# A change to a kernel

A Trainium2 kernel in raw Bass. Each change is traced through the code before it is run; then its result is given, and at the end why.

## The inputs

From the reference program:

~~~python
D_MODEL = 1024
BATCH = 1
SEQ = 256
DEPTH = 2
GRID_W = 64
CTX_LEN = 256
N_MIXERS = 2
N_A = (DEPTH + 1) // 2
N_B = DEPTH // 2
MLA_HEADS = 8
QK_NOPE = 128
QK_ROPE = 64
V_DIM = 128
QK_DIM = QK_NOPE + QK_ROPE
Q_LORA = 384
KV_LORA = 256
ROPE_THETA = 10000.0
Q_BLOCK = 128
GM_CHUNK = 128
GM_GROUPS = 8
GM_HALF = 2 * D_MODEL
GM_GROUP_DIM = GM_HALF // GM_GROUPS
FFN_HIDDEN = 4 * D_MODEL
N_MOD = 6
EPS = 1e-6
REL_BUCKETS = 32
REL_MAX_EXACT = 16
REL_MAX_DIST = 128
ATTN_HEADS = 8
GLA_HEADS = 4
GLA_DK = 64
GLA_DV = 128
GLA_RANK = 16
GLA_TAU = 16.0
GLA_CHUNK = 64
SWA_HEADS = ATTN_HEADS
SWA_KV_HEADS = 2
SWA_DH = 64
SWA_WINDOW = 128
MOBA_HEADS = ATTN_HEADS
MOBA_KV_HEADS = 2
MOBA_DH = 128
MOBA_BLOCK = 256
MOBA_TOPK = 3
MOBA_Q_CHUNK = 32
A_WIDTH = GLA_HEADS * GLA_DV
B_WIDTH = SWA_HEADS * SWA_DH
C_WIDTH = MOBA_HEADS * MOBA_DH
EVEN_WIDTH = A_WIDTH + B_WIDTH
EVEN_COLS = 2832
ODD_SPLITS = (C_WIDTH, MOBA_KV_HEADS * MOBA_DH, MOBA_KV_HEADS * MOBA_DH, C_WIDTH)
def setup_inputs(seed=0):
    out = dict(first_inputs(seed))
    for name, value in second_inputs(seed + 1).items():
        if name != "x":
            out[name + "_2"] = value
    return out
def setup_inputs(seed=0):
    import zlib
    import numpy as np
    out = dict(_drawn_inputs(seed))
    spreads = {}
    factors = {'ctx': 2.887,
     'norm_mix_g': 2.79,
     'mla_q_a_norm': 8.0,
     'mla_kv_a_norm': 8.0,
     'mla_q_norm': 8.0,
     'mla_k_norm': 8.0,
     'gm_ln_g': 4.91,
     'gm_ln_b': 8.0,
     'gm_bs': 4.926,
     'norm_gain_2': 3.822,
     'final_gain_2': 2.902,
     'rel_bias_2': 3.108,
     'gla_b_up_2': 3.451,
     'gla_norm_gain_2': 8.0,
     'swa_sinks_2': 8.0}
    for name, (base, spread) in spreads.items():
        noise = np.random.default_rng([zlib.crc32(name.encode()), seed]).standard_normal(out[name].shape)
        drawn = base * np.exp(spread * noise) if base else spread * noise
        out[name] = __import__('jax').numpy.asarray(drawn.astype(out[name].dtype))
    for name, factor in factors.items():
        out[name] = (out[name] * factor).astype(out[name].dtype)
    return out
~~~

## The kernel

This version passes the check below. Parts that the changes do not touch are left out, as marked.

~~~python
import numpy as np
from contextlib import ExitStack
import concourse.bass as bass
from concourse import mybir
P = 128
D = 1024
KT = D // P
S = 256
CTX = 256
SC = S + CTX
H = 8
Q_LORA, KV_LORA, ROPE = 384, 256, 64
FFN = 4096
GM = 2048
CW = 1024
RING = 4
ADA_FIRST = 16
QK = 192
TAU = 16.0
EPS = 1e-6
NEG = -1e30
MASKW = 384
ADA_MODS = 10
STAGES = [
# ... lines 25 to 33 left out
    def __init__(self):
        self.chunk0, self.group0 = {}, {}
        self.after_chunk, self.after_group = [], []
        steps = 0
        for name, ends in STAGES:
            self.chunk0[name] = len(self.after_chunk)
            self.group0[name] = len(self.after_group)
            for n in ends:
                self.after_group += [steps + i + 1 for i in range(n)]
                steps += max(1, n)
                self.after_chunk.append(steps)
        self.chunks, self.groups = len(self.after_chunk), len(self.after_group)
SPLITS = [
# ... lines 47 to 50 left out
def written(i):
    base = split_base()
    return i + 1 - sum(32 for name in ("ffn0_hid", "ffn1_hid") if i > base[name])
def split_base():
    base, n = {}, 0
    for name, k in SPLITS:
        base[name] = n
        n += k
    return base
VECS = [
# ... lines 61 to 65 left out
def vec_offsets():
    at, n = {}, 0
    for name, k in VECS:
        at[name] = (n, n + k)
        n += k
    return at, n
def build_program(nc, vecs, consts, gm_rows, rel_ext, x_in, ctx_in, ada, weights,
                  gm_ws, gla_w_up, out):
    fp32, fp32r = mybir.dt.float32, mybir.dt.float32r
    ALU, ACT, AX = mybir.AluOpType, mybir.ActivationFunctionType, mybir.AxisListType
# ... lines 76 to 81 left out
    scratch = nc.dram_tensor("bias_by_distance", (16, MASKW), fp32, kind="Internal").ap()
    hold = ExitStack()
    with hold:
        def sb(name, shape, dt=fp32, stack=hold):
            return stack.enter_context(nc.sbuf_tensor(name, shape, dt))
        def sem(name):
            return hold.enter_context(nc.semaphore(name))
# ... lines 89 to 97 left out
        mod_in = sb("mod_in", [P, 2 * KT, 2])
        mods = sb("mods", [P, ADA_MODS, KT])
        gain = sb("gain", [P, 5, KT])
        act_hi = sb("act_hi", [P, KT, S], fp32r)
        act_lo = sb("act_lo", [P, KT, S], fp32r)
        tile_f32 = sb("tile_f32", [P, 4, S])
        sq = sb("sq", [P, KT, S])
        std = sb("std", [P, SC])
        rstd = sb("rstd", [P, SC])
        square_sum = sb("square_sum", [P, 2, S])
        eps = sb("eps", [P, 1])
        ones = sb("ones", [P, P])
        mean = sb("mean", [P, P])
        small = sb("small", [P, 96])
        with ExitStack() as mla:
            with ExitStack() as first:
                in_hi = sb("mla_in_hi", [P, KT, SC], fp32r, first)
                in_lo = sb("mla_in_lo", [P, KT, SC], fp32r, first)
            kn = sb("kn", [P, H, SC], fp32, mla)
# ... lines 117 to 119 left out
                sq_ctx = sb("sq_ctx", [P, KT, CTX], fp32, first)
# ... lines 121 to 194 left out
        bank = [hold.enter_context(nc.psum_tensor(f"bank{i}", [P, 512], fp32)) for i in range(8)]
        def V(name, a=0, n=None):
            lo, hi = vec_at[name]
            return vec[:, lo + a:hi if n is None else lo + a + n]
        ws_sum = sq[:, 0:4, :].rearrange("p a (b c) -> p (a b) c", c=P)
        bs_all = sq[:, 4:8, :].rearrange("p a (b c) -> p (a b) c", c=P)
        def squares_before(norm):
            return 0 if norm == 0 else 8 * (norm + 1)
        def ada_end(m):
            return KT * (m + 1) if m < 4 else KT * (m // 2 * 2 + 2)
        def sq_k(h):
            return sq[:, 2 * (h % 4):2 * (h % 4) + 2, :].rearrange("p a b -> p (a b)")
# ... lines 207 to 209 left out
        def one_column(j):
            return const[:, P + 7 - j:P + 15 - j]
# ... lines 212 to 222 left out
        setup = sem("setup")
        squared, square_sums, sums_ready, std_ready = (
            sem(n) for n in ("squared", "square_sums", "sums_ready", "std_ready"))
# ... lines 226 to 233 left out
            def __init__(self, name):
                (self.scores, self.logits, self.negmax, self.probs, self.normed, self.turned,
                 self.turned_read, self.values) = (
                    sem(f"{name}_{n}") for n in ("scores", "logits", "negmax", "probs", "normed",
                                                 "turned", "turned_read", "values"))
# ... lines 239 to 253 left out
        def at(value, it, per_body):
            return value if it is None else value + it * per_body
        ONES, IDS, MEAN = 1, 2, 3
        @block.sync
        def _(sp):
            def load_weights(c, it=None):
                slot = c % RING
                if it is not None or c >= RING:
                    sp.wait_ge(weight_lo, at(c - RING + 1, it, 8))
                row = c if it is None else ds(c + it * 8, 1)
                src = weights[row] if it is None else weights[row].rearrange("o p n -> (o p) n")
                sp.dma_start(raw[:, slot, :], src).then_inc(raw_in[slot], 16)
            def load_ada(a, it=None):
                slot = a % RING
                if it is not None or a >= RING:
                    sp.wait_ge(ada_used, at(a - RING + 1, it, 4))
                else:
                    sp.wait_ge(first_used, ADA_FIRST - RING + 1 + a)
                a += ADA_FIRST
                src = ada[a] if it is None else ada[ds(a + it * 4, 1)].rearrange("o p n -> (o p) n")
                sp.dma_start(ada_raw[:, slot, :], src).then_inc(ada_in[slot], 16)
# ... lines 275 to 321 left out
        def _(pe):
            def split_product(dst, w, a, start, stop, weights_move=False):
                if weights_move:
                    w, a = a, w
                pe.matmul(dst, w[0], a[0], start=start, stop=False)
                pe.matmul(dst, w[0], a[1], start=False, stop=False)
                return pe.matmul(dst, w[1], a[0], start=False, stop=stop)
            def weight(c, col, width):
                slot = c % RING
                return w_hi[:, slot, col:col + width], w_lo[:, slot, col:col + width]
            def project(name, k_tiles, a, width=S, tiles=KT, locals_=None, it=None, per=0, a_wait=None):
                c0, n0 = chunk0[name], group0[name]
                for i in (range(len(dict(STAGES)[name])) if locals_ is None else locals_):
                    pe.wait_ge(weight_lo, at(c0 + i + 1, it, 8))
                    for t in range(tiles):
                        g, k = divmod(i * tiles + t, k_tiles)
                        n = n0 + g
                        if k == 0 and n >= 2:
                            pe.wait_ge(evacuated, at(n - 1, it, per))
                        if g == 0 and a_wait is not None:
                            pe.wait_ge(split_lo, a_wait(k))
                        last = split_product(bank[n % 2][:, 0:width], weight(c0 + i, t * P, P), a(k),
                                             k == 0, k == k_tiles - 1)
                        if k == k_tiles - 1 or t == tiles - 1:
                            last.then_inc(matmul_steps, 1)
                    yield i
            def run(stage):
                for _ in stage:
                    pass
            def project_tokens(name, chunks, banks, a, k_chunk, width, it=None, groups=(), a_wait=None):
                c0 = chunk0[name]
                k_all = k_chunk * len(chunks)
                for x_, i in enumerate(chunks):
                    pe.wait_ge(weight_lo, at(c0 + i + 1, it, 8))
                    for tt in range(2):
                        if x_ == 0:
                            pe.wait_ge(evacuated, groups[tt])
                        for kk in range(k_chunk):
                            k = x_ * k_chunk + kk
                            if tt == 0 and a_wait is not None:
                                pe.wait_ge(split_lo, a_wait(k))
                            hi, lo = a(k)
                            last = split_product(
                                bank[banks[tt]][:, 0:width], weight(c0 + i, kk * width, width),
                                (hi[:, tt * P:(tt + 1) * P], lo[:, tt * P:(tt + 1) * P]),
                                k == 0, k == k_all - 1, weights_move=True)
                        if tt == 1 or x_ == len(chunks) - 1:
                            last.then_inc(matmul_steps, 1)
            def act(k):
                return act_hi[:, k, :], act_lo[:, k, :]
            def sum_squares(norm):
                pe.wait_ge(square_sums, (norm + (norm > 0) + 1) * (KT - 2))
                pe.matmul(bank[4][:, 0:S], mean[:], square_sum[:, 0, :], start=True, stop=False)
                pe.wait_ge(squared, squares_before(norm) + KT)
                pe.matmul(bank[4][:, 0:S], mean[:], sq[:, KT - 1, :], start=False, stop=True).then_inc(sums_ready, 1)
            def modulation_column(m, o):
                return pe.matmul(bank[7][:, (m % 2) * KT + o:(m % 2) * KT + o + 1],
                                 ada_acc[:, m % 2, o * P:(o + 1) * P], ones[:, 0:1], start=True, stop=True)
            def modulation_columns(mods_):
                for m in mods_:
                    pe.wait_ge(ada_used, ada_end(m))
                    if m >= 1:
                        pe.wait_ge(mods_ready, m)
                    for o in range(KT):
                        last = modulation_column(m, o)
                    last.then_inc(ada_cols, 1)
            def first_columns(m):
                pe.wait_ge(rows_ready, m + 1)
                for o in range(m * KT, (m + 1) * KT):
                    last = pe.matmul(bank[7][:, 2 * o:2 * o + 2], mod_rows[:, o * P:(o + 1) * P],
                                     ident[0:2, 0:2], start=True, stop=True)
                last.then_inc(first_cols, 1)
            pe.wait_ge(small_in, 32)
            pe.wait_ge(silu_ready, 2)
            for o in range(ADA_FIRST):
# ... lines 397 to 399 left out
                    last = pe.matmul(bank[2 * m + half][0:2, :], silu_c[:, k, :],
                                     ada_raw[:, o % RING, half * 512:(half + 1) * 512],
                                     start=k == 0, stop=k == KT - 1)
                last.then_inc(first_used, 1)
                if o == 11:
                    first_columns(0)
            pe.wait_ge(setup, MEAN)
            sum_squares(0)
            first_columns(1)
            stage = project("q_a", 8, lambda k: (in_hi[:, k, CTX:SC], in_lo[:, k, CTX:SC]),
                            a_wait=lambda k: k + 1)
            next(stage)
            pe.wait_ge(square_sums, 2 * (KT - 2))
            pe.matmul(bank[5][:, 0:CTX], mean[:], square_sum[:, 1, :], start=True, stop=False)
            pe.wait_ge(squared, 2 * KT)
            pe.matmul(bank[5][:, 0:CTX], mean[:], sq_ctx[:, KT - 1, :], start=False, stop=True).then_inc(sums_ready, 1)
            run(stage)
            stage = project("kv_a", 8, lambda k: (in_hi[:, k, :], in_lo[:, k, :]), width=SC,
                            a_wait=lambda k: KT + k + 1)
            next(stage)
            pe.wait_ge(evacuated, group0["q_a"] + 3)
            for k in range(3):
                last = pe.matmul(bank[4][:, 0:S], ones[:], sq[:, k, :], start=k == 0, stop=k == 2)
            last.then_inc(lora_sums, 1)
            run(stage)
            pe.wait_ge(evacuated, group0["kv_a"] + 3)
# ... lines 426 to 429 left out
            def query_sums(i):
                pe.wait_ge(q_squared, i + 1)
                n, col, sel = (1, i, ones[:, 0:1]) if i < H else (2, H + 2 * (i - H), const[:, P + 16:P + 18])
                for qt in range(2):
                    at_ = qt * 2 * H + col
                    last = pe.matmul(bank[6][:, at_:at_ + n], sq[:, i % 8, qt * P:(qt + 1) * P], sel,
                                     start=True, stop=True)
                last.then_inc(q_sums, 1)
            stage = project("q_b", 3, lambda k: (cq_hi[:, k, :], cq_lo[:, k, :]), tiles=6,
                            a_wait=lambda k: split0["cq"] + k + 1)
            for i in stage:
                if i > 0:
# ... lines 442 to 447 left out
            run(project("kv_b_k", 2, lambda k: (ckv_hi[:, k, :], ckv_lo[:, k, :]), width=SC,
                        a_wait=lambda k: split0["ckv"] + 4))
            pe.wait_ge(rope_in, 16)
            for p_ in range(4):
# ... lines 452 to 454 left out
            pe.wait_ge(pe_gained, 5)
            pe.matmul(bank[3][:, 0:S], rot, kpe[:, CTX:SC], start=True, stop=True).then_inc(rotated, 1)
            for h in range(H):
                pe.wait_ge(k_squared, h + 1)
# ... lines 459 to 471 left out
            def key_spread(h):
                if h < 2:
                    pe.wait_ge(evacuated, group0["kv_b_v"] + 8)
                else:
                    pe.wait_ge(k_ready, h - 1)
                pe.matmul(bank[h % 2][:], ident[0:H, h:h + 1].to_broadcast([H, P]), rstd[0:H, :],
                          start=True, stop=True).then_inc(k_spread, 1)
            def latent_scores(u):
                h, qt = divmod(u, 2)
                r = slice((h % 2) * ROPE, (h % 2 + 1) * ROPE)
                tok = slice(qt * P, (qt + 1) * P)
                pe.wait_ge(k_ready, h + 1)
                if u >= 2:
                    pe.wait_ge(latent.probs, u - 1)
                pe.matmul(bank[4 + u % 2][:], qn[:, h, tok], kn[:, h, :], start=True, stop=False)
                pe.matmul(bank[4 + u % 2][:], qr[r, h // 2, tok], kr[r, h // 2, :],
                          start=False, stop=True).then_inc(latent.scores, 1)
            def latent_turn(u):
                pe.wait_ge(latent.normed, u + 1)
                if u < 2:
                    pe.wait_ge(mods_ready, 2)
                else:
                    pe.wait_ge(latent.turned_read, u - 1)
                for kt in range(4):
                    last = pe.transpose(bank[6 + u % 2][:, kt * P:(kt + 1) * P],
                                        p_mla[:, u % 2, kt * P:(kt + 1) * P], ident)
                last.then_inc(latent.turned, 1)
            def latent_values(h):
                pe.wait_ge(latent.turned_read, 2 * h + 2)
                if h >= 2:
                    pe.wait_ge(split_src, split0["mla_o"] + h - 1)
                for kt in range(4):
                    last = pe.matmul(bank[2 + h % 2][:, 0:S], v_mla[:, kt, h * P:(h + 1) * P],
                                     pt_mla[:, h % 2, kt, :], start=kt == 0, stop=kt == 3)
                last.then_inc(latent.values, 1)
            modulation_columns([1])
            pe.wait_ge(k_rstd, 1)
            key_spread(0)
            key_spread(1)
            pe.wait_ge(q_ready, 1)
            latent_scores(0)
            latent_scores(1)
            for u in range(2 * H):
                if u % 2 == 0 and u // 2 + 2 < H:
                    key_spread(u // 2 + 2)
                if u + 2 < 2 * H:
                    latent_scores(u + 2)
                latent_turn(u)
                if u % 2 == 0 and u > 0:
                    latent_values(u // 2 - 1)
            latent_values(H - 1)
            modulation_columns([2])
            run(project("mla_out", 8, act, a_wait=lambda k: split0["mla_o"] + k + 1))
            pe.wait_ge(table_in, 48)
            for t in range(2):
                pe.matmul(bank[5 + t][0:H, 0:MASKW], rel[:], onehot[:, t, :],
                          start=True, stop=True).then_inc(table_sums, 1)
            sum_squares(1)
            modulation_columns([3])
            def turn_biases(part):
                if part == 0:
                    pe.wait_ge(table_skewed, 16)
                for i in (2 * part, 2 * part + 1):
                    pe.matmul(bank[5 + i % 2][:], anti[:], bias[:, 2 * i:2 * i + 2, :],
                              start=True, stop=True).then_inc(bias_turned, 1)
            def ffn(up, down_, split, norm, mods_up, mods_down):
                hidden = split0[split + "_hid"]
                with pe.Fori(0, 4) as it:
                    run(project(up, 8, act, locals_=range(8), it=it, per=8,
                                a_wait=lambda k: split0[split + "_in"] + k + 1))
                modulation_columns(mods_up)
                with pe.Fori(0, 4) as it:
                    run(project(down_, 32, lambda k: (hid_hi[:, k, :], hid_lo[:, k, :]),
                                locals_=range(8), it=it, per=2, a_wait=lambda k: hidden + k + 1))
                sum_squares(norm)
                modulation_columns(mods_down)
                turn_biases(norm - 2)
            ffn("ffn0_up", "ffn0_down", "ffn0", 2, [4, 5], [6, 7])
            with pe.Fori(0, 2) as it:
                for b in range(2):
                    n = group0["gm_v"] + 2 * b
                    project_tokens("gm_v", range(4 * b, 4 * b + 4), (3 - 2 * b - 1, 3 - 2 * b), act, 2, 512,
                                   it=it, groups=(at(n - 2, it, 4), at(n - 2, it, 4)),
                                   a_wait=(lambda k: split0["gm_in"] + k + 1) if b == 0 else None)
            pe.wait_ge(gm_in, 32)
            pe.wait_ge(mods_ready, 8)
# ... lines 558 to 575 left out
            with pe.Fori(0, 2) as it:
                run(project("gm_out", 16, lambda k: (s_hi[:, k, :], s_lo[:, k, :]), locals_=range(8),
                            it=it, per=4, a_wait=lambda k: split0["gm_s"] + k + 1))
            sum_squares(3)
            turn_biases(1)
            ffn("ffn1_up", "ffn1_down", "ffn1", 4, [], [])
            def scores(att_, heads, u):
                h, qt = divmod(u, 2)
                q, k_, _ = heads(h)
                if u >= 2:
                    pe.wait_ge(att_.logits, u - 1)
                pe.matmul(bank[4 + u % 2][:, 0:(qt + 1) * P], q[:, qt * P:(qt + 1) * P],
                          k_[:, 0:(qt + 1) * P], start=True, stop=True).then_inc(att_.scores, 1)
            def turn(att_, u, src):
                pe.wait_ge(att_.normed, u + 1)
                if u >= 2:
                    pe.wait_ge(att_.turned_read, u - 1)
                for kt in range(u % 2 + 1):
                    last = pe.transpose(bank[6 + u % 2][:, kt * P:(kt + 1) * P],
                                        src[:, u % 2, kt * P:(kt + 1) * P], ident)
                last.then_inc(att_.turned, 1)
            def values(att_, heads, h, turned, part, slot, bank_free):
                pe.wait_ge(att_.turned_read, 2 * h + 2)
                pe.wait_ge(split_src, written(bank_free - 1))
                v = heads(h)[2]
                for qt in range(2):
                    for kt in range(qt + 1):
                        last = pe.matmul(bank[2 + slot % 2][part, qt * P:(qt + 1) * P], v(kt),
                                         turned[:, (2 * h + qt) % 4, kt, :], start=kt == 0, stop=kt == qt)
                last.then_inc(att_.values, 1)
            def even_in(k):
                return split0["even_in"] + k + 1
# ... lines 608 to 629 left out
            def pair(h):
                return slice((h % 2) * 64, (h % 2 + 1) * 64)
# ... lines 632 to 665 left out
            def window_heads(h):
                r = pair(h)
                return bq[r, h // 2, :], bk[r, :], lambda kt: bv_tok[:, kt, (h % 2) * 64:(h % 2 + 1) * 64]
            def attention(att_, heads, probs, turned, part, paired, i0):
                scores(att_, heads, 0)
                scores(att_, heads, 1)
                for u in range(2 * H):
                    if u + 2 < 2 * H:
                        scores(att_, heads, u + 2)
                    turn(att_, u, probs)
                    if u % 2 == 0 and u > 0:
                        value_step(att_, heads, u // 2 - 1, turned, part, paired, i0)
                value_step(att_, heads, H - 1, turned, part, paired, i0)
            def value_step(att_, heads, h, turned, part, paired, i0):
                slot = h // 2 if paired else h
                values(att_, heads, h, turned, part(h), slot, i0 + max(slot - 1, 0))
            pe.wait_ge(g_std, 4)
            pe.wait_ge(split_src, written(split0["even_o"] + 3))
            attention(window, window_heads, prob, prob_t, pair, True, split0["even_o"] + 4)
            run(project("even_out", 8, act, a_wait=lambda k: split0["even_o"] + k + 1))
            sum_squares(5)
            turn_biases(3)
            run(project("odd_f", 8, act, a_wait=lambda k: split0["odd_in"] + k + 1))
            n = group0["odd_v"]
            project_tokens("odd_v", range(2), (2, 3), act, 4, S, groups=(n - 2, n - 2))
            def block_heads(h):
                return cq_o[:, h, :], ck_o[:, h // 4, :], lambda kt: cv_o[:, kt, (h // 4) * P:(h // 4 + 1) * P]
            pe.wait_ge(evacuated, group0["odd_v"] + 2)
            pe.wait_ge(bias_ready, 8)
            attention(blocks, block_heads, prob_o, prob_t_o, lambda h: slice(0, P), False, split0["odd_o"])
            run(project("odd_out", 8, act, a_wait=lambda k: split0["odd_o"] + k + 1))
            sum_squares(6)
        @block.scalar
        def _(act):
            def convert(c, it=None, per=0):
                if c >= n_chunks:
                    return
                slot = c % RING
                act.wait_ge(raw_in[slot], at(16 * (1 + c // RING), it, 32))
                if c >= RING:
                    act.wait_ge(matmul_steps, at(after_chunk[c - RING], it, per))
                act.activation(w_hi[:, slot, :], raw[:, slot, :], ACT.Copy).then_inc(weight_hi, 1)
            def split(i, hi):
                act.wait_ge(split_src, written(i))
                act.activation(hi, tile_f32[:, i % 4, :], ACT.Copy).then_inc(split_hi, 1)
            def evacuate(name, g, dst, func=ACT.Copy, scale=1.0, width=S, it=None, groups=0, steps=0,
                         bank_=None, square=None):
                n = group0[name] + g
                src = bank[n % 2 if bank_ is None else bank_][:, 0:width]
                act.wait_ge(matmul_steps, at(after_group[n], it, steps))
                if square is not None:
                    act.activation(square, src, ACT.Square)
                act.activation(dst, src, func, scale=scale).then_inc(evacuated, 1)
            def root(dst, src, n, wait, value, done):
                act.wait_ge(wait, value)
                act.activation(dst, src, ACT.Sqrt, scale=1.0 / n, bias=eps[0:dst.shape[0], :]).then_inc(done, 1)
            def square_residual(name, k, it=None, groups=0):
                act.wait_ge(evacuated, at(group0[name] + k + 1, it, groups))
                o = k if it is None else ds(it * groups + k, 1)
                act.activation(sq[:, o, :], x[:, o, :], ACT.Square).then_inc(squared, 1)
            act.wait_ge(small_in, 32)
            act.activation(silu_c[:, :, 0], V("c"), ACT.Silu).then_inc(silu_ready, 1)
            act.activation(silu_c[:, :, 1], V("c_ctx"), ACT.Silu).then_inc(silu_ready, 1)
            act.wait_ge(x_in_sem, 16)
            for k in range(KT):
                act.activation(sq[:, k, :], x[:, k, :], ACT.Square).then_inc(squared, 1)
            act.wait_ge(setup, IDS)
            root(std[:, CTX:SC], bank[4][:, 0:S], 1, sums_ready, 1, std_ready)
            convert(0)
            convert(1)
            for k in range(KT):
                split(k, in_hi[:, k, CTX:SC])
            act.wait_ge(ctx_in_sem, 16)
            for k in range(KT):
                act.activation(sq_ctx[:, k, :], ctx[:, k, :], ACT.Square).then_inc(squared, 1)
            convert(2)
            convert(3)
            root(std[:, 0:CTX], bank[5][:, 0:CTX], 1, sums_ready, 2, std_ready)
            for g in range(3):
                for k in range(3 * g, min(3 * g + 3, KT)):
                    split(KT + k, in_hi[:, k, 0:CTX])
                evacuate("q_a", g, cq[:, g, :], square=sq[:, g, :])
                convert(g + 4)
            evacuate("kv_a", 0, ckv[:, 0, :], width=SC, square=sq_lora[:, 0, :])
            convert(7)
            root(std[:, CTX:SC], bank[4][:, 0:S], Q_LORA, lora_sums, 1, lora_std)
            for k in range(3):
# ... lines 753 to 797 left out
            def output_projection(name):
                for g in range(KT):
                    if g > 0:
                        square_residual(name, g - 1)
                    convert(chunk0[name] + g + 4)
                square_residual(name, KT - 1)
            output_projection("mla_out")
            def bias_part(part):
                for i in (2 * part, 2 * part + 1):
                    act.wait_ge(bias_turned, i + 1)
                    act.activation(bias[:, 2 * i:2 * i + 2, :],
                                   bank[5 + i % 2][:].rearrange("p (a b) -> p a b", a=2),
                                   ACT.Copy).then_inc(bias_ready, 1)
            def norm(number, name):
                root(std[:, 0:S], bank[4][:, 0:S], 1, sums_ready, number + 2, std_ready)
                for k in range(KT):
                    split(split0[name] + k, act_hi[:, k, :])
# ... lines 815 to 964 left out
        def _(dve):
            own = [0]
            def then(ins):
                own[0] += 1
                ins.then_inc(dve_own, 1)
                dve.wait_ge(dve_own, own[0])
            def convert(c, it=None):
                if c >= n_chunks:
                    return
                slot = c % RING
                dve.wait_ge(weight_hi, at(c + 1, it, 8))
                dve.tensor_tensor(w_lo[:, slot, :], raw[:, slot, :], w_hi[:, slot, :].bitcast(fp32),
                                  ALU.subtract).then_inc(weight_lo, 1)
            def modulate(a):
                m, k = divmod(a, KT)
                dve.wait_ge(ada_in[a % RING], 16 * ((ADA_FIRST + a) // RING + 1))
                src, dst, c_ = ada_raw[:, a % RING, :], ada_acc[:, m % 2, :], silu_c[:, k, 0:1]
                if k == 0:
                    if m >= 2:
                        dve.wait_ge(ada_cols, m - 1)
                    dve.tensor_scalar(dst, src, c_, None, ALU.mult).then_inc(ada_used, 1)
                else:
                    dve.wait_ge(ada_used, a)
                    dve.scalar_tensor_tensor(dst, src, c_, dst, ALU.mult, ALU.add).then_inc(ada_used, 1)
            def modulate_pair(a, it):
                q = a % 4
                dve.wait_ge(ada_in[q], at(16 * ((ADA_FIRST + a) // RING + 1), it, 16))
                dve.wait_ge(ada_used, at(a - 1, it, 4))
                dst = ada_acc[:, q % 2, :]
                k = it * 2 + (a % 16) // 2
                dve.scalar_tensor_tensor(dst, ada_raw[:, q, :], silu_c[:, ds(k, 1), 0], dst,
                                         ALU.mult, ALU.add).then_inc(ada_used, 1)
            def clear_accumulators(m):
                dve.wait_ge(ada_cols, m)
                then(dve.memset(ada_acc[:], 0.0))
            def modulation(m):
                b = V("ada_b0", (2 + m) * KT, KT) if m < 4 else V("ada_b1", (m - 4) * KT, KT)
                dve.wait_ge(ada_cols, m + 1)
                dve.tensor_tensor(mods[:, m, :], bank[7][:, (m % 2) * KT:(m % 2 + 1) * KT], b,
                                  ALU.add).then_inc(mods_ready, 1)
                dve.wait_ge(mods_ready, m + 1)
            def gain_of(i, scale, g):
                then(dve.scalar_tensor_tensor(gain[:, i, :], scale, 1.0, g, ALU.add, ALU.mult))
            def normed_tile(i, src, g, rs, shift=None):
                if i >= 4:
                    dve.wait_ge(split_lo, i - 3)
                dst = tile_f32[:, i % 4, :]
                ins = dve.scalar_tensor_tensor(dst, src, g, rs, ALU.mult, ALU.mult)
                if shift is not None:
                    then(ins)
                    ins = dve.tensor_scalar(dst, dst, shift, None, ALU.add)
                ins.then_inc(split_src, 1)
            def inverse_root(tok, number):
                dve.wait_ge(std_ready, number)
                then(dve.reciprocal(rstd[:, tok], std[:, tok]))
            def norm(number, name, g, shift=None):
                inverse_root(slice(0, S), number + 2)
                for k in range(KT):
                    normed_tile(split0[name] + k, x[:, k, :], g(k), rstd[:, 0:S],
                                None if shift is None else shift(k))
            def residual(name, g, gate=None, it=None, groups=0, steps=0):
                n = group0[name] + g
                dve.wait_ge(matmul_steps, at(after_group[n], it, steps))
                dve.wait_ge(evacuated, at(n, it, groups))
                if it is None:
                    dst, src = x[:, g, :], bank[n % 2][:, 0:S]
                else:
                    dst, src = x[:, ds(it * groups + g, 1), :], bank[n % 2][:, 0:S].unsqueeze(1)
                if gate is None:
                    dve.tensor_tensor(dst, src, dst, ALU.add).then_inc(evacuated, 1)
                else:
                    dve.scalar_tensor_tensor(dst, src, gate, dst, ALU.mult, ALU.add).then_inc(evacuated, 1)
            dve.wait_ge(small_in, 32)
            for m in range(2):
# ... lines 1039 to 1043 left out
            inverse_root(slice(CTX, SC), 1)
            dve.wait_ge(first_cols, 2)
            then(dve.tensor_tensor(mod_in[:], bank[7][:, 0:32].rearrange("p (m c) -> p m c", c=2),
                                   V("ada_b0", 0, 16).unsqueeze(2).to_broadcast([P, 16, 2]), ALU.add))
            for s_ in range(2):
                gain_of(s_, mod_in[:, KT:2 * KT, s_], V("norm_mix_g", 0, KT))
            dve.wait_ge(x_in_sem, 16)
            for k in range(KT):
                normed_tile(k, x[:, k, :], gain[:, 0, k:k + 1], rstd[:, CTX:SC], mod_in[:, k, 0:1])
                if k % 4 == 1:
                    convert(k // 4)
            convert(2)
            convert(3)
            inverse_root(slice(0, CTX), 2)
            dve.wait_ge(ctx_in_sem, 16)
            for k in range(KT):
                normed_tile(KT + k, ctx[:, k, :], gain[:, 1, k:k + 1], rstd[:, 0:CTX], mod_in[:, k, 1:2])
            for c in range(4):
                convert(c + 4)
                modulate(c)
            dve.wait_ge(lora_std, 1)
            then(dve.reciprocal(rstd[:, CTX:SC], std[:, CTX:SC]))
            for k in range(3):
                normed_tile(split0["cq"] + k, cq[:, k, :], V("q_a_norm", k, 1), rstd[:, CTX:SC])
            convert(8)
            modulate(4)
            convert(9)
# ... lines 1071 to 1102 left out
            then(dve.reciprocal(q_scale[:, 1], q_scale[:, 0]))
            then(dve.tensor_scalar(q_scale[:, 0], q_scale[:, 1], QK ** -0.5, None, ALU.mult))
            dve.tensor_scalar(q_scale[:, 1], q_scale[:, 0], -1.0, None, ALU.mult).then_inc(q_ready, 1)
            dve.wait_ge(q_ready, 1)
            dve.wait_ge(k_std, 1)
            dve.reciprocal(rstd[0:H, :], std[0:H, :]).then_inc(k_rstd, 1)
            for c in (14, 15):
                convert(c + 4)
                modulate(c)
            modulation(1)
            def final_key(h):
                r = slice((h % 2) * ROPE, (h % 2 + 1) * ROPE)
                dve.wait_ge(k_spread, h + 1)
                dve.scalar_tensor_tensor(kn[:, h, :], kn[:, h, :], gqk[:], bank[h % 2][:], ALU.mult, ALU.mult)
                dve.tensor_tensor(kr[r, h // 2, :], kpe[r, :], bank[h % 2][r, :], ALU.mult).then_inc(k_ready, 1)
            def normalise(a, u, dst, sinks=False, rows=64):
                dve.wait_ge(a.probs, u + 1)
                total = small[:, rows + u:rows + u + 1]
                if sinks:
                    total = small[:, 64 + u:65 + u]
                    then(dve.tensor_tensor(total, small[:, rows + u:rows + u + 1], small[:, 32 + u:33 + u], ALU.add))
                then(dve.reciprocal(small[:, 80 + u:81 + u], total))
                dve.tensor_scalar(dst, dst, small[:, 80 + u:81 + u], None, ALU.mult).then_inc(a.normed, 1)
            final_key(0)
            final_key(1)
            for u in range(2 * H + 4):
                h, qt = divmod(u, 2)
                if u < 2 * H:
                    dve.wait_ge(latent.scores, u + 1)
                    then(dve.reduce_max(small[:, u:u + 1], bank[4 + u % 2][:], AX.X))
                    dve.tensor_tensor(small[:, 48 + u:49 + u], small[:, u:u + 1], q_scale[:, 1, qt, h:h + 1],
                                      ALU.mult).then_inc(latent.negmax, 1)
                if 1 <= u <= 2 * H:
                    normalise(latent, u - 1, p_mla[:, (u - 1) % 2, :])
                if u < 2 * H:
                    if qt == 0 and h + 2 < H:
                        final_key(h + 2)
                    if qt == 1:
                        modulate(16 + u - 1)
                        modulate(16 + u)
                if qt == 0 and 2 <= h < H + 2:
                    i = split0["mla_o"] + h - 2
                    dve.wait_ge(latent.values, h - 1)
                    dve.wait_ge(split_lo, i - 3)
# ... lines 1147 to 1149 left out
            for g in range(KT):
                residual("mla_out", g, mods[:, 0, g:g + 1])
                convert(chunk0["mla_out"] + g + 4)
            def ffn(stage, pairs, gate):
                up, down_ = stage + "_up", stage + "_down"
                if pairs:
# ... lines 1156 to 1325 left out
            inverse_root(slice(0, S), 8)
            for k in range(KT):
                dve.scalar_tensor_tensor(result[:, k, :], x[:, k, :], V("final_gain", k, 1), rstd[:, 0:S],
                                         ALU.mult, ALU.mult).then_inc(out_ready, 1)
        @block.gpsimd
        def _(pool):
            def split(i, hi, lo):
                pool.wait_ge(split_hi, i + 1)
                pool.tensor_tensor(lo, tile_f32[:, i % 4, :], hi.bitcast(fp32), ALU.subtract).then_inc(split_lo, 1)
            def add_squares(dst, src, before, total):
                for k in range(1, KT - 1):
                    pool.wait_ge(squared, before + k + 1)
                    if k > 1:
                        pool.wait_ge(square_sums, total * (KT - 2) + k - 1)
                    pool.tensor_tensor(dst, src[:, 0, :] if k == 1 else dst, src[:, k, :],
                                       ALU.add).then_inc(square_sums, 1)
            def sum_squares(norm):
                add_squares(square_sum[:, 0, :], sq, squares_before(norm), norm + (norm > 0))
            def split_input(name):
                for k in range(KT):
                    split(split0[name] + k, act_hi[:, k, :], act_lo[:, k, :])
            pool.memset(ones[:], 1.0).then_inc(setup, 1)
            pool.memset(eps[:], EPS).then_inc(setup, 1)
            pool.memset(mean[:], 1.0 / D).then_inc(setup, 1)
            sum_squares(0)
            for k in range(KT):
                split(k, in_hi[:, k, CTX:SC], in_lo[:, k, CTX:SC])
            add_squares(square_sum[:, 1, :], sq_ctx, KT, 1)
            for k in range(KT):
                split(KT + k, in_hi[:, k, 0:CTX], in_lo[:, k, 0:CTX])
            for k in range(3):
                split(split0["cq"] + k, cq_hi[:, k, :], cq_lo[:, k, :])
            for k in range(4):
                tok = slice((k % 2) * S, (k % 2 + 1) * S)
                split(split0["ckv"] + k, ckv_hi[:, k // 2, tok], ckv_lo[:, k // 2, tok])
            for i in range(12):
                pool.wait_ge(evacuated, group0["q_b"] + i + 1)
                if i >= 8:
                    pool.wait_ge(q_sums, i - 7)
                q = qn[:, i, :] if i < H else qr[:, i - H, :]
                pool.tensor_tensor(sq[:, i % 8, :], q, q, ALU.mult).then_inc(q_squared, 1)
            pool.wait_ge(q_sums, 12)
            for h in range(H):
                pool.wait_ge(evacuated, group0["kv_b_k"] + h + 1)
                if h >= 4:
                    pool.wait_ge(k_sums, h - 3)
                pool.tensor_tensor(sq_k(h), kn[:, h, :], kn[:, h, :], ALU.mult).then_inc(k_squared, 1)
            split_input("mla_o")
            sum_squares(1)
            def ffn(stage, norm):
                split_input(stage + "_in")
                with pool.Fori(0, 4) as it:
                    for g in range(8):
                        i = split0[stage + "_hid"] + g
                        pool.wait_ge(evacuated, at(group0[stage + "_up"] + g + 1, it, 8))
                        pool.tensor_tensor(tile_f32[:, i % 4, :], relu[:, g % 2, :], relu[:, g % 2, :],
                                           ALU.mult).then_inc(hid_squared, 1)
                        pool.wait_ge(hid_squared, at(32 * (stage == "ffn1") + g + 1, it, 8))
                        pool.wait_ge(split_hi, at(i + 1, it, 8))
                        pool.tensor_tensor(hid_lo[:, ds(it * 8 + g, 1), :], tile_f32[:, i % 4:i % 4 + 1, :],
                                           hid_hi[:, ds(it * 8 + g, 1), :].bitcast(fp32),
# ... lines 1387 to 1389 left out
            split_input("gm_in")
            pool.dma_start(ws[:], gm_ws).then_inc(gm_in, 16)
            pool.dma_start(sq[:, 4:8, :].rearrange("p a b -> p (a b)"), gm_rows.partition_broadcast(P)).then_inc(gm_in, 16)
            for t in range(GM // P):
                split(split0["gm_s"] + t, s_hi[:, t, :], s_lo[:, t, :])
            sum_squares(3)
            ffn("ffn1", 4)
            pool.wait_ge(sums_ready, 6)
            pool.dma_start(w_up[:], gla_w_up).then_inc(masks_in, 16)
            pool.dma_start(masks[:], consts["masks"]).then_inc(masks_in, 16)
            pool.memset(att[:], 0.0).then_inc(att_zero, 1)
            split_input("even_in")
            split_input("even_o")
# ... lines 1403 to 1442 left out
def tiles(w, n_out=None):
    k, n = w.shape[0] // P, w.shape[1] // P
    return w.reshape(k, P, n, P).transpose(2, 1, 0, 3)
def chunks_of(w):
    t = tiles(w)
    n, p, k, _ = t.shape
    flat = t.transpose(0, 2, 1, 3).reshape(n * k, P, P)
    per = 6 if k == 3 else 8
    flat = flat.reshape(n * k // per, per, P, P).transpose(0, 2, 1, 3).reshape(-1, P, per * P)
    return np.concatenate([flat, np.zeros((flat.shape[0], P, CW - per * P), w.dtype)], -1)
def chunks_by_token(w, width):
    k, per, n = w.shape[0] // P, CW // width, w.shape[1] // width
    return w.reshape(k // per, per, P, n, width).transpose(3, 0, 2, 1, 4).reshape(-1, P, CW)
def kernel(**inputs):
# ... lines 1457 to 1459 left out
    def cols(v):
        return v.reshape(-1, P).T
    def feature_major(m):
        return m.T.reshape(-1, P, m.shape[0]).transpose(1, 0, 2)
# ... lines 1464 to 1485 left out
    def paired(w):
        return w.reshape(-1, 2, 4, 64).transpose(0, 2, 1, 3).reshape(-1, 512)
# ... lines 1488 to 1521 left out
    def declare(name, v):
        return nc.dram_tensor(name, v.shape, mybir.dt.from_np(v.dtype), kind="ExternalInput").ap()
    args = {name: declare(name, v) for name, v in arrays.items()}
    const_args = {name: declare("const_" + name, v) for name, v in consts.items()}
    out = nc.dram_tensor("out", (P, KT, S), mybir.dt.float32, kind="ExternalOutput").ap()
# ... lines 1527 to 1532 left out
~~~

## The check

Each version is built for the chip and then run in the instruction-level simulator with its race detector on. The run must end, and the outputs must be finite and agree with the reference within bounds. A version can fail by a data race, a semaphore race, a deadlock, NaN or inf, wrong values, a read of memory that it has not written, or a refusal by the build. The simulator fills memory that was never written with NaN and refuses most reads of bytes that still belong to an earlier tile.

## Change 1, to the kernel above

~~~diff
--- before.py
+++ after.py
@@ -504,7 +504,6 @@
                     last = pe.matmul(bank[2 + h % 2][:, 0:S], v_mla[:, kt, h * P:(h + 1) * P],
                                      pt_mla[:, h % 2, kt, :], start=kt == 0, stop=kt == 3)
                 last.then_inc(latent.values, 1)
-            modulation_columns([1])
             pe.wait_ge(k_rstd, 1)
             key_spread(0)
             key_spread(1)
@@ -517,6 +516,8 @@
                 if u + 2 < 2 * H:
                     latent_scores(u + 2)
                 latent_turn(u)
+                if u == 0:
+                    modulation_columns([1])
                 if u % 2 == 0 and u > 0:
                     latent_values(u // 2 - 1)
             latent_values(H - 1)
@@ -1109,7 +1110,6 @@
             for c in (14, 15):
                 convert(c + 4)
                 modulate(c)
-            modulation(1)
             def final_key(h):
                 r = slice((h % 2) * ROPE, (h % 2 + 1) * ROPE)
                 dve.wait_ge(k_spread, h + 1)
@@ -1134,6 +1134,8 @@
                                       ALU.mult).then_inc(latent.negmax, 1)
                 if 1 <= u <= 2 * H:
                     normalise(latent, u - 1, p_mla[:, (u - 1) % 2, :])
+                if u == 1:
+                    modulation(1)
                 if u < 2 * H:
                     if qt == 0 and h + 2 < H:
                         final_key(h + 2)
~~~

### Trace

1. The hunks, in order.
 - PE, before the attention: `modulation_columns([1])` goes. It touches `ada_used`, `mods_ready`, `ada_cols`, bank 7 columns 8 to 15 and `ada_acc[:, 1]`.
 - PE, loop over `u`: the same call now follows `latent_turn(u)` when `u == 0`.
 - DVE: `modulation(1)` before `final_key` goes. It touches `ada_cols`, bank 7, `mods[:, 1]` and `mods_ready`.
 - DVE, loop over `u`: `modulation(1)` now follows `normalise(latent, 0, ...)` at `u == 1`.

2. Hunk 1: which waits leave PE before `key_spread(0)`? For m = 1 the call waits `ada_used >= ada_end(1)` = 8 * 2 = 16, and `mods_ready >= 1`. The first implied that DVE had run `modulate(15)`, which stands after the `k_rstd` increment and after `q_ready`. Does the attention start lose an order it needs? PE still waits `k_rstd, 1` before it reads `rstd[0:H, :]`, and `q_ready, 1` before `latent_scores(0)`. `key_spread(0)` and `(1)` wait `evacuated` at `group0["kv_b_v"] + 8` before overwriting banks 0 and 1. The direct operands keep their waits.

3. Start of the attention, by hand.
 - PE: `key_spread(0)`, `key_spread(1)` make `k_spread` 2. DVE then runs `final_key(0)` and `final_key(1)`, so `k_ready` is 2. Both DVE calls no longer sit behind `modulation(1)`, and neither reads `mods`.
 - PE: `latent_scores(0)` waits `k_ready >= 1`, `latent_scores(1)` waits `k_ready >= 2`; banks 4 and 5 are written and `latent.scores` is 2.
 - DVE u = 0: the maximum from bank 4, `latent.negmax` 1, then `final_key(2)`, which waits `k_spread >= 3`.
 - PE u = 0: `key_spread(2)` waits `k_ready >= 1`, met, and gives `k_spread` 3. `latent_scores(2)` waits `k_ready >= 2` and `latent.probs >= 1`. The ScalarE lines that raise `latent.probs` are left out.

4. Next on PE is `latent_turn(0)`. It waits `latent.normed >= 1`, then, by `if u < 2:`, `pe.wait_ge(mods_ready, 2)`. Can `mods_ready` be 2 at that point? The printed increment is in `modulation(m)`, `.then_inc(mods_ready, 1)`, followed by `dve.wait_ge(mods_ready, m + 1)`. That trailing wait fixes the count: after `modulation(0)` it is 1, and 2 arrives from `modulation(1)`.

5. What does `modulation(1)` need? `dve.wait_ge(ada_cols, m + 1)` is `ada_cols >= 2`. In `modulation_columns`, `ada_cols` rises once per m, by `last.then_inc(ada_cols, 1)`. The call for m = 0 gives 1; the call for m = 1 gives 2. The later `[2]` call stands after the attention.

6. Where is that second increment now? The added lines place `modulation_columns([1])` after `latent_turn(u)` in the PE program at u = 0. The sequencer issues the PE stream in order, and the reorder window pulls only LDWEIGHTS forward, by the Trainium skill's page on TensorE; the MATMULs remain in program order. The columns' matmuls therefore cannot pass the transposes held by the wait.

7. The cycle is closed:
 - PE at `latent_turn(0)`: `mods_ready` is 1, needs 2.
 - DVE at u = 1, after `normalise(latent, 0, ...)`: `modulation(1)` holds `ada_cols` at 1, needs 2.
 - The increment of `ada_cols` sits behind PE's own wait.
 Could some omitted line raise either count earlier? An extra `mods_ready` increment would shift all the m + 1 counts, such as `pe.wait_ge(mods_ready, 8)` after eight modulations; the printed numbering leaves no spare increment.

8. Hunk 4, data side. `modulate(16)` and `modulate(17)` come at u = 1, after `modulation(1)`. `modulate(16)` has m = 2, k = 0 and waits `ada_cols >= 1` before writing `ada_acc[:, 0]`; column 1's half is not overwritten before `modulate(24)`, which waits `ada_cols >= 2`. The accumulators are thus protected.

9. Bank 7 as a second suspicion: `latent_turn(1)` writes all of bank 7, where `modulation(1)` reads columns 8 to 15. Its wait `mods_ready >= 2` orders that. `latent_turn(0)` uses bank 6, yet carries the same wait because the test is `u < 2`. The bank assignment would not collide, but the wait exists all the same.

10. Weighing: no printed access before the stop loses its order, and the stop does not depend on timing, since every schedule has PE meeting `mods_ready >= 2` before it can issue the columns. ScalarE and the remaining engines then run dry behind `latent.turned`. The forecast is a deadlock at `latent_turn(0)`, with DVE stuck in `modulation(1)`.

Verdict before the run: it deadlocks (chance of passing: 2 in 100).

### Result

The version deadlocked.

~~~text
DeadlockException: Deadlock detected!
simulate(): machine quiescent with 24 timeline(s) still parked — deadlock:
  core 0 I-1022: parked on SemWait { wait: SyncWait { sync_type: semaphore, id: 129, ant_name: Some("mods_ready"), wait_mode: sem_ge_imm, wait_value: Some(2), wait_reg: None }, receive_overhead_ns: 29 }
  core 0 I-170: parked on SemWait { wait: SyncWait { sync_type: semaphore, id: 127, ant_name: Some("ada_used"), wait_mode: sem_ge_imm, wait_value: Some(17), wait_reg: None }, receive_overhead_ns: 0 }
  core 0 I-5363: parked on SemWait { wait: SyncWait { sync_type: semaphore, id: 158, ant_name: Some("latent_turned"), wait_mode: sem_ge_imm, wait_value: Some(1), wait_reg: None }, receive_overhead_ns: 8 }
  core 0 I-7322: parked on SemWait { wait: SyncWait { sync_type: semaphore, id: 128, ant_name: Some("ada_cols"), wait_mode: sem_ge_imm, wait_value: Some(2), wait_reg: None }, receive_overhead_ns: 7 }
  core 0 I-9318: parked on SemWait { wait: SyncWait { sync_type: semaphore, id: 120, ant_name: Some("split_hi"), wait_mode: sem_ge_imm, wait_value: Some(24), wait_reg: None }, receive_overhead_ns: 35 }
[cut]
~~~

## Trying a fix

Steps 4 to 7 found it: `mods_ready` parked at 2 is PE in `latent_turn(0)`, `ada_cols` parked at 2 is DVE in `modulation(1)`. The listing is cut. Only `latent_turn(1)` overwrites bank 7, so the wait belongs there alone; narrowing it keeps both moved calls in place.

~~~diff
--- before.py
+++ after.py
@@ -489,7 +489,7 @@
             def latent_turn(u):
                 pe.wait_ge(latent.normed, u + 1)
-                if u < 2:
+                if u == 1:
                     pe.wait_ge(mods_ready, 2)
-                else:
+                elif u >= 2:
                     pe.wait_ge(latent.turned_read, u - 1)
                 for kt in range(4):
~~~

`latent_turn(0)` now needs only `latent.normed` 1, so PE reaches the columns, `ada_cols` becomes 2 and `modulation(1)` gives `mods_ready` 2 before `latent_turn(1)`. The risk is an earlier reader of bank 6 that the removed wait had covered. DVE raises `latent.normed` after `q_ready`, `k_rstd` and everything that preceded them, so that order should survive. ScalarE's attention lines are left out, which leaves a small doubt. Chance of passing: 93 in 100.

The patched version passed the check.

The pass confirms that the cycle is gone and that no race shows at bank 6; the patched version was not run on a chip. The patch cures the fault, adds no order and gives up no part of the change. "Only `latent_turn(1)` overwrites bank 7" is false: `bank[6 + u % 2]` sends every odd `u` there. `latent_turn(1)` is the first, and PE issues the others behind it.

## Why change 1 failed

An increment must not stand behind a wait of its own engine that depends on it. The rule comes from the code's stream order; the Trainium skill's TensorE page keeps matmuls in program order, only LDWEIGHTS being pulled ahead, so a chip would hang too (not run). Before the change the columns were issued ahead of the attention and `modulation(1)` ran before `final_key(0)`, so the wait could be met.

The trace in hindsight. The forecast was right, and steps 4 to 7 decided it. Step 3 is false in one place: "`latent_scores(1)` waits `k_ready >= 2`". For u = 1, `divmod(1, 2)` gives h = 0, so `pe.wait_ge(k_ready, h + 1)` asks for 1; the 2 first appears at u = 2. The deadlock does not depend on it.

Step 10 is too broad where it puts all the remaining engines behind `latent.turned`: the `ada_used` wait at 17 fits `load_ada` on the sync engine, which is held by DVE's stop in `modulation(1)`.

Step 3 left the ScalarE lines for `latent.probs` unseen, and step 7 inferred that no unseen line raises `mods_ready` early; the parked counts settle both. Step 9 saw that `latent_turn(0)` uses bank 6 and that the bank 7 overlap is ordered by the wait; the patched version keeps that order through `u == 1`.

To carry over. When a producer call is moved later in one engine's stream, check every wait that now stands before it on that engine, including one for a bank the step does not use, and follow it through the other engine back to the moved increment.
